# Rescheduling the mLSTM tail: deferred loads of the last output block and final gain, and splitting the per-pair output step into head gating and output multiply

A Trainium2 kernel in raw Bass, reviewed for correctness before it was run.

## The reference

~~~python
import jax, jax.numpy as jnp
from jax import lax
import numpy as np
D_MODEL = 1024
BATCH = 1
SEQ = 1024
DEPTH = 1
D_CONV = D_MODEL
CONV_A_WIDTH = 31
D_RNN = 1536
N_RNN_HEADS = 16
RNN_HEAD_DIM = D_RNN // N_RNN_HEADS
CONV_B_WIDTH = 4
LRU_C = 8.0
D_FF = 4 * D_MODEL
EPS = 1e-6
SPLITS = (D_CONV, D_CONV, D_RNN, D_RNN, D_MODEL, D_MODEL)
D_IN = sum(SPLITS)
def rms_norm(x, g):
    xf = x.astype(jnp.float32)
    y = xf * lax.rsqrt(jnp.mean(xf * xf, axis=-1, keepdims=True) + EPS)
    return (y * g.astype(jnp.float32)).astype(x.dtype)
def layer_norm(x, g, b):
    xf = x.astype(jnp.float32)
    mu = jnp.mean(xf, axis=-1, keepdims=True)
    xc = xf - mu
    y = xc * lax.rsqrt(jnp.mean(xc * xc, axis=-1, keepdims=True) + EPS)
    return (y * g.astype(jnp.float32) + b.astype(jnp.float32)).astype(x.dtype)
def causal_depthwise_conv(u, w, b):
    k = w.shape[0]
    y = lax.conv_general_dilated(
        u, w[:, None, :].astype(u.dtype), window_strides=(1,), padding=[(k - 1, 0)],
        dimension_numbers=("NWC", "WIO", "NWC"), feature_group_count=u.shape[-1])
    return y + b
def block_diag_linear(x, w, b):
    bsz, s, c = x.shape
    xh = x.reshape(bsz, s, N_RNN_HEADS, RNN_HEAD_DIM)
    y = jnp.einsum("bshi,hij->bshj", xh, w).reshape(bsz, s, c)
    return y + b
def rg_lru(x, w_a, b_a, w_x, b_x, lam):
    s = x.shape[1]
    r = jax.nn.sigmoid(block_diag_linear(x, w_a, b_a).astype(jnp.float32))
    i = jax.nn.sigmoid(block_diag_linear(x, w_x, b_x).astype(jnp.float32))
    log_a = -LRU_C * r * jax.nn.softplus(-lam.astype(jnp.float32))
    a = jnp.exp(log_a)
    mult = jnp.sqrt(-jnp.expm1(2.0 * log_a))
    is_start = (jnp.arange(s) == 0)[None, :, None]
    mult = jnp.where(is_start, 1.0, mult)
    bterm = mult * i * x.astype(jnp.float32)
    def combine(left, right):
        a_l, b_l = left
        a_r, b_r = right
        return a_r * a_l, a_r * b_l + b_r
    _, h = lax.associative_scan(combine, (a, bterm), axis=1)
    return h.astype(x.dtype)
def first_inputs(seed: int = 0) -> dict:
    key = jax.random.key(seed)
    ks = jax.random.split(key, 32)
    f32 = jnp.float32
    L = DEPTH
    def nrm(k, shape, scale):
        return jax.random.normal(k, shape, f32) * scale
    x = jax.random.normal(ks[0], (BATCH, SEQ, D_MODEL), f32)
    g_mix = 1.0 + nrm(ks[1], (L, D_MODEL), 0.02)
    w_in = nrm(ks[2], (L, D_MODEL, D_IN), D_MODEL ** -0.5)
    b_in = nrm(ks[3], (L, D_IN), 0.02)
    conv_a_w = nrm(ks[4], (L, CONV_A_WIDTH, D_CONV), CONV_A_WIDTH ** -0.5)
    conv_a_b = nrm(ks[5], (L, D_CONV), 0.02)
    ln_g = 1.0 + nrm(ks[6], (L, D_CONV), 0.02)
    ln_b = nrm(ks[7], (L, D_CONV), 0.02)
    w_a_out = nrm(ks[8], (L, D_CONV, D_MODEL), D_CONV ** -0.5)
    conv_b_w = nrm(ks[9], (L, CONV_B_WIDTH, D_RNN), CONV_B_WIDTH ** -0.5)
    conv_b_b = nrm(ks[10], (L, D_RNN), 0.02)
    w_rg_a = nrm(ks[11], (L, N_RNN_HEADS, RNN_HEAD_DIM, RNN_HEAD_DIM), RNN_HEAD_DIM ** -0.5)
    b_rg_a = nrm(ks[12], (L, D_RNN), 0.02)
    w_rg_x = nrm(ks[13], (L, N_RNN_HEADS, RNN_HEAD_DIM, RNN_HEAD_DIM), RNN_HEAD_DIM ** -0.5)
    b_rg_x = nrm(ks[14], (L, D_RNN), 0.02)
    a0 = jax.random.uniform(ks[15], (L, D_RNN), f32, 0.9, 0.999)
    s0 = a0 ** (1.0 / LRU_C)
    lam = jnp.log(s0) - jnp.log1p(-s0)
    w_b_out = nrm(ks[16], (L, D_RNN, D_MODEL), D_RNN ** -0.5)
    w_o = nrm(ks[17], (L, D_MODEL, D_MODEL), D_MODEL ** -0.5)
    g_mlp = 1.0 + nrm(ks[18], (L, D_MODEL), 0.02)
    w_1 = nrm(ks[19], (L, D_MODEL, D_FF), D_MODEL ** -0.5)
    w_2 = nrm(ks[20], (L, D_FF, D_MODEL), D_FF ** -0.5)
    g_final = 1.0 + nrm(ks[21], (D_MODEL,), 0.02)
    return {"x": x, "g_mix": g_mix, "w_in": w_in, "b_in": b_in,
            "conv_a_w": conv_a_w, "conv_a_b": conv_a_b, "ln_g": ln_g, "ln_b": ln_b,
            "w_a_out": w_a_out, "conv_b_w": conv_b_w, "conv_b_b": conv_b_b,
            "w_rg_a": w_rg_a, "b_rg_a": b_rg_a, "w_rg_x": w_rg_x, "b_rg_x": b_rg_x,
            "lam": lam, "w_b_out": w_b_out, "w_o": w_o, "g_mlp": g_mlp,
            "w_1": w_1, "w_2": w_2, "g_final": g_final}
def first_block(x, g_mix, w_in, b_in, conv_a_w, conv_a_b, ln_g, ln_b, w_a_out,
              conv_b_w, conv_b_b, w_rg_a, b_rg_a, w_rg_x, b_rg_x, lam, w_b_out,
              w_o, g_mlp, w_1, w_2, g_final):
    cuts = np.cumsum(SPLITS)[:-1].tolist()
    for l in range(DEPTH):
        h = rms_norm(x, g_mix[l])
        z = jnp.einsum("bsd,de->bse", h, w_in[l]) + b_in[l]
        va, ga, xb, gb, sa, sb = jnp.split(z, cuts, axis=-1)
        u = va * jax.nn.sigmoid(ga)
        u = causal_depthwise_conv(u, conv_a_w[l], conv_a_b[l])
        u = jax.nn.silu(layer_norm(u, ln_g[l], ln_b[l]))
        y_a = jnp.einsum("bsc,cd->bsd", u, w_a_out[l])
        v = causal_depthwise_conv(xb, conv_b_w[l], conv_b_b[l])
        v = rg_lru(v, w_rg_a[l], b_rg_a[l], w_rg_x[l], b_rg_x[l], lam[l])
        y_b = jnp.einsum("bsc,cd->bsd", v * jax.nn.gelu(gb), w_b_out[l])
        m = jax.nn.sigmoid(sa) * y_a + jax.nn.sigmoid(sb) * y_b
        x = x + jnp.einsum("bsd,de->bse", m, w_o[l])
        h = rms_norm(x, g_mlp[l])
        f = jnp.square(jax.nn.relu(jnp.einsum("bsd,df->bsf", h, w_1[l])))
        x = x + jnp.einsum("bsf,fd->bsd", f, w_2[l])
    return rms_norm(x, g_final)
CHUNK = 64
GROUP_W = 512
N_GROUPS = 3
D_MIX = N_GROUPS * GROUP_W
H_A = 4
DH_A = GROUP_W // H_A
CONV_K = 4
POOL_WINDOWS = (2, 4, 8, 16)
N_POOL = len(POOL_WINDOWS)
DC_B = GROUP_W // N_POOL
H_C = 4
DH_C = GROUP_W // H_C
N_MEM = 256
_SIZES = (2 * GROUP_W, GROUP_W, GROUP_W, GROUP_W, 2 * H_A, GROUP_W, GROUP_W, GROUP_W, GROUP_W)
N_IN = sum(_SIZES)
_OFFS = tuple(int(v) for v in np.cumsum(_SIZES)[:-1])
def rmsnorm(x, g):
    xf = x.astype(jnp.float32)
    y = xf * lax.rsqrt(jnp.mean(xf * xf, axis=-1, keepdims=True) + EPS)
    return (y * g.astype(jnp.float32)).astype(x.dtype)
def causal_dwconv(x, w, b):
    S = x.shape[1]
    xp = jnp.pad(x, ((0, 0), (CONV_K - 1, 0), (0, 0)))
    return b + sum(xp[:, j:j + S] * w[j] for j in range(CONV_K))
def mlstm_chunkwise(q, k, v, ig, logf):
    B, S, H, D = q.shape
    NC, L = S // CHUNK, CHUNK
    to_c = lambda a: a.reshape(B, NC, L, H, D).transpose(0, 3, 1, 2, 4)
    q, k, v = to_c(q), to_c(k), to_c(v)
    ig = ig.reshape(B, NC, L, H).transpose(0, 3, 1, 2)
    logf = logf.reshape(B, NC, L, H).transpose(0, 3, 1, 2)
    b = jnp.cumsum(logf, axis=-1)
    bL = b[..., -1]
    g = bL[..., None] - b + ig
    gmax = jnp.max(g, axis=-1)
    w = jnp.exp(g - gmax[..., None])
    kv_loc = jnp.einsum('bhcld,bhcle->bhcde', k * w[..., None], v)
    n_loc = jnp.einsum('bhcld,bhcl->bhcd', k, w)
    def step(carry, inp):
        C, n, m = carry
        kv_c, n_c, bL_c, gmax_c = inp
        m_new = jnp.maximum(bL_c + m, gmax_c)
        a = jnp.exp(bL_c + m - m_new)
        bc = jnp.exp(gmax_c - m_new)
        C_new = a[..., None, None] * C + bc[..., None, None] * kv_c
        n_new = a[..., None] * n + bc[..., None] * n_c
        return (C_new, n_new, m_new), (C, n, m)
    init = (jnp.zeros((B, H, D, D), jnp.float32), jnp.zeros((B, H, D), jnp.float32),
            jnp.zeros((B, H), jnp.float32))
    mv = lambda a: jnp.moveaxis(a, 2, 0)
    _, (C_prev, n_prev, m_prev) = lax.scan(step, init, (mv(kv_loc), mv(n_loc), mv(bL), mv(gmax)))
    C_prev = jnp.moveaxis(C_prev, 0, 2)
    n_prev = jnp.moveaxis(n_prev, 0, 2)
    m_prev = jnp.moveaxis(m_prev, 0, 2)
    causal = jnp.tril(jnp.ones((L, L), dtype=bool))
    dmat = jnp.where(causal, b[..., :, None] - b[..., None, :] + ig[..., None, :], -jnp.inf)
    inter = b + m_prev[..., None]
    m_t = jnp.maximum(inter, jnp.max(dmat, axis=-1))
    s = jnp.einsum('bhcld,bhcsd->bhcls', q, k) * jnp.exp(dmat - m_t[..., None])
    a_t = jnp.exp(inter - m_t)
    num = a_t[..., None] * jnp.einsum('bhcld,bhcde->bhcle', q, C_prev) + jnp.einsum('bhcls,bhcse->bhcle', s, v)
    den = a_t * jnp.einsum('bhcld,bhcd->bhcl', q, n_prev) + jnp.sum(s, axis=-1)
    h = num / jnp.maximum(jnp.abs(den), jnp.exp(-m_t))[..., None]
    return h.transpose(0, 2, 3, 1, 4).reshape(B, S, H, D)
def mlstm_branch(qk_raw, v, o, ig, fg, conv_w, conv_b, norm_g):
    B, S, _ = v.shape
    f32 = jnp.float32
    qk = jax.nn.silu(causal_dwconv(qk_raw, conv_w, conv_b))
    q, k = jnp.split(qk, 2, axis=-1)
    q = q.astype(f32).reshape(B, S, H_A, DH_A)
    k = k.astype(f32).reshape(B, S, H_A, DH_A) * (DH_A ** -0.5)
    vh = v.astype(f32).reshape(B, S, H_A, DH_A)
    h = mlstm_chunkwise(q, k, vh, ig.astype(f32), jax.nn.log_sigmoid(fg.astype(f32)))
    h = jax.nn.sigmoid(o.astype(f32)).reshape(B, S, H_A, DH_A) * h
    h = h * lax.rsqrt(jnp.mean(h * h, axis=-1, keepdims=True) + EPS)
    h = h * norm_g.astype(f32).reshape(H_A, DH_A)
    return h.reshape(B, S, GROUP_W).astype(v.dtype)
def pool_branch(u, w, scale):
    B, S, _ = u.shape
    uf = u.astype(jnp.float32).reshape(B, S, N_POOL, DC_B)
    cs = jnp.cumsum(uf, axis=1)
    t1 = jnp.arange(1, S + 1, dtype=jnp.float32)
    pooled = []
    for gi, win in enumerate(POOL_WINDOWS):
        c = cs[:, :, gi]
        lo = jnp.pad(c, ((0, 0), (win, 0), (0, 0)))[:, :S]
        cnt = jnp.minimum(t1, float(win))[None, :, None]
        pooled.append((c - lo) / cnt)
    p = (jnp.stack(pooled, axis=2) - uf).astype(u.dtype)
    y = jnp.einsum('bsgc,gcd->bsgd', p, w).reshape(B, S, GROUP_W)
    return y * scale
def mem_attn_branch(qc, mem, mem_norm_g, w_kv):
    B, S, _ = qc.shape
    mn = rmsnorm(mem, mem_norm_g)
    kv = mn @ w_kv
    km, vm = jnp.split(kv, 2, axis=-1)
    km = km.reshape(B, N_MEM, H_C, DH_C)
    vm = vm.reshape(B, N_MEM, H_C, DH_C)
    q = qc.reshape(B, S, H_C, DH_C)
    s = jnp.einsum('bshd,bmhd->bhsm', q, km).astype(jnp.float32) * (DH_C ** -0.5)
    p = jax.nn.softmax(s, axis=-1).astype(vm.dtype)
    return jnp.einsum('bhsm,bmhd->bshd', p, vm).reshape(B, S, GROUP_W)
def second_inputs(seed: int = 0) -> dict:
    key = jax.random.key(seed)
    ks = jax.random.split(key, 16)
    nrm = jax.random.normal
    f32 = jnp.float32
    x = nrm(ks[0], (BATCH, SEQ, D_MODEL), f32)
    mem = nrm(ks[1], (BATCH, N_MEM, D_MODEL), f32)
    norm_g = 1.0 + 0.1 * nrm(ks[2], (DEPTH, D_MODEL), f32)
    w_in = nrm(ks[3], (DEPTH, D_MODEL, N_IN), f32) * D_MODEL ** -0.5
    b_i = 0.1 * nrm(ks[4], (DEPTH, H_A), f32)
    b_f = jnp.linspace(3.0, 6.0, H_A, dtype=f32)[None, :] + 0.1 * nrm(ks[5], (DEPTH, H_A), f32)
    b_gates = jnp.concatenate([b_i, b_f], axis=-1)
    conv_w = nrm(ks[6], (DEPTH, CONV_K, 2 * GROUP_W), f32) * CONV_K ** -0.5
    conv_b = 0.02 * nrm(ks[7], (DEPTH, 2 * GROUP_W), f32)
    mlstm_norm_g = 1.0 + 0.1 * nrm(ks[8], (DEPTH, GROUP_W), f32)
    pool_w = nrm(ks[9], (DEPTH, N_POOL, DC_B, DC_B), f32) * DC_B ** -0.5
    pool_scale = 1.0 + 0.1 * nrm(ks[10], (DEPTH, GROUP_W), f32)
    mem_norm_g = 1.0 + 0.1 * nrm(ks[11], (DEPTH, D_MODEL), f32)
    w_mem_kv = nrm(ks[12], (DEPTH, D_MODEL, 2 * GROUP_W), f32) * D_MODEL ** -0.5
    w_out = nrm(ks[13], (DEPTH, D_MIX, D_MODEL), f32) * D_MIX ** -0.5
    final_norm_g = 1.0 + 0.1 * nrm(ks[14], (D_MODEL,), f32)
    return {"x": x, "mem": mem, "norm_g": norm_g, "w_in": w_in, "b_gates": b_gates,
            "conv_w": conv_w, "conv_b": conv_b, "mlstm_norm_g": mlstm_norm_g,
            "pool_w": pool_w, "pool_scale": pool_scale, "mem_norm_g": mem_norm_g,
            "w_mem_kv": w_mem_kv, "w_out": w_out, "final_norm_g": final_norm_g}
def second_block(x, mem, norm_g, w_in, b_gates, conv_w, conv_b, mlstm_norm_g, pool_w, pool_scale,
              mem_norm_g, w_mem_kv, w_out, final_norm_g):
    for l in range(DEPTH):
        h = rmsnorm(x, norm_g[l])
        proj = h @ w_in[l]
        qk_raw, v, o, z_a, gates, u, z_b, qc, z_c = jnp.split(proj, _OFFS, axis=-1)
        gates = gates + b_gates[l]
        ig, fg = gates[..., :H_A], gates[..., H_A:]
        y_a = mlstm_branch(qk_raw, v, o, ig, fg, conv_w[l], conv_b[l], mlstm_norm_g[l]) * jax.nn.silu(z_a)
        y_b = pool_branch(u, pool_w[l], pool_scale[l]) * jax.nn.silu(z_b)
        y_c = mem_attn_branch(qc, mem, mem_norm_g[l], w_mem_kv[l]) * jax.nn.silu(z_c)
        x = x + jnp.concatenate([y_a, y_b, y_c], axis=-1) @ w_out[l]
    return rmsnorm(x, final_norm_g)
def setup_inputs(seed=0):
    out = dict(first_inputs(seed))
    for name, value in second_inputs(seed + 1).items():
        if name != "x":
            out[name + "_2"] = value
    return out
def reference(
    x, g_mix, w_in, b_in, conv_a_w, conv_a_b, ln_g, ln_b, w_a_out, conv_b_w, conv_b_b, w_rg_a,
    b_rg_a, w_rg_x, b_rg_x, lam, w_b_out, w_o, g_mlp, w_1, w_2, g_final, mem_2, norm_g_2,
    w_in_2, b_gates_2, conv_w_2, conv_b_2, mlstm_norm_g_2, pool_w_2, pool_scale_2, mem_norm_g_2,
    w_mem_kv_2, w_out_2, final_norm_g_2,
):
    x = first_block(
        x, g_mix, w_in, b_in, conv_a_w, conv_a_b, ln_g, ln_b, w_a_out, conv_b_w, conv_b_b,
        w_rg_a, b_rg_a, w_rg_x, b_rg_x, lam, w_b_out, w_o, g_mlp, w_1, w_2, g_final,
    )
    return second_block(
        x, mem_2, norm_g_2, w_in_2, b_gates_2, conv_w_2, conv_b_2, mlstm_norm_g_2, pool_w_2,
        pool_scale_2, mem_norm_g_2, w_mem_kv_2, w_out_2, final_norm_g_2,
    )
_drawn_inputs = setup_inputs
def setup_inputs(seed=0):
    import zlib
    import numpy as np
    out = dict(_drawn_inputs(seed))
    spreads = {}
    factors = {'g_mix': 4.681,
     'conv_a_b': 3.622,
     'ln_g': 16.255,
     'ln_b': 26.858,
     'b_rg_a': 8.0,
     'b_rg_x': 8.0,
     'g_mlp': 3.041,
     'conv_b_2': 40.015,
     'mem_norm_g_2': 8.0,
     'mlstm_norm_g_2': 4.378,
     'pool_scale_2': 4.824}
    for name, (base, spread) in spreads.items():
        noise = np.random.default_rng([zlib.crc32(name.encode()), seed]).standard_normal(out[name].shape)
        drawn = base * np.exp(spread * noise) if base else spread * noise
        out[name] = __import__('jax').numpy.asarray(drawn.astype(out[name].dtype))
    for name, factor in factors.items():
        out[name] = (out[name] * factor).astype(out[name].dtype)
    return out
~~~

## The kernel before

This version passed the check below.

Parts that the change does not touch are left out, as marked.

~~~python
import concourse.bass as bass
from concourse import mybir
from contextlib import ExitStack
F32 = mybir.dt.float32
F32R = mybir.dt.float32r
ALU = mybir.AluOpType
ACT = mybir.ActivationFunctionType
P = 128
HALF = 512
KB = 1024
SEQ = 1024
D = 1024
D_RNN = 1536
HEADS, HEAD = 16, 96
TAPS_A, TAPS_B = 31, 4
LAG = 1
D_FF = 4096
EPS = 1e-6
LRU_C = 8.0
GROUP = 512
HD = 128
NH = GROUP // HD
TAPS_C = 4
N_MEM = 256
WINDOWS = (2, 4, 8, 16)
NT = SEQ // P
DT = D // P
BIG = 3.0e38
Z_VA, Z_GA, Z_XB, Z_GB, Z_SA, Z_SB = 0, D, 2 * D, 2 * D + D_RNN, 2 * D + 2 * D_RNN, 3 * D + 2 * D_RNN
Y_QK, Y_V, Y_O, Y_ZA = 0, 2 * GROUP, 3 * GROUP, 4 * GROUP
Y_G = 5 * GROUP
Y_U = Y_G + 2 * NH
Y_ZB, Y_QC, Y_ZC = Y_U + GROUP, Y_U + 2 * GROUP, Y_U + 3 * GROUP
PARAMS = [("g_mix", 8), ("b_in", 56), ("conv_a_b", 8), ("ln_g", 8), ("ln_b", 8), ("conv_b_b", 12),
# ... lines 35 to 37 left out
ROWS = sum(n for _, n in PARAMS)
assert ROWS == 4 * P
class Queue:
    def __init__(self, sem):
        self.sem, self.count, self.program = sem, 0, []
    def op(self, make, *waits, inc=True):
        self.program.append((list(flat(waits)), make, (self.sem, 1) if inc else None))
        self.count += inc
        return self.sem, self.count
    def dma(self, make, landing, *waits):
        landing.count += 16
        self.program.append((list(flat(waits)), make, (landing.sem, 16)))
        return landing.sem, landing.count
    def wait(self, *waits):
# ... lines 52 to 73 left out
def build_program(nc, A, out, stop=None):
    ctx = ExitStack()
    with ctx:
        sem = lambda name: ctx.enter_context(nc.semaphore(name))
# ... lines 78 to 112 left out
        C = lambda name, j: par[:, offsets[name] + j:offsets[name] + j + 1]
        CH = lambda name, j: parh[:, offsets[name] + j:offsets[name] + j + 1]
        banks = [ctx.enter_context(nc.psum_tensor(f"bank{i}", [P, HALF], F32)) for i in range(8)]
        NB = 7
# ... lines 117 to 136 left out
        def load(i):
            key, pieces, kt, cols, clear = plan[i]
            r, n = i % 2, kt * cols
            waits = [raw_free[r]]
            if clear:
                waits = [pool.op(lambda e: e.memset(raw[r][:], 0.0), waits)]
            view = raw[r][:, 0:n].rearrange("p (k c) -> p k c", k=kt)
            for where, src in pieces:
                got = sp.dma(lambda e, d=view[:, :, where[0]:where[1]], s=src: e.dma_start(d, s), raw_landed[r], waits)
            return got
        loads = {}
# ... lines 148 to 175 left out
        def product(target, terms, waits, start=True, stop=True):
            last = len(terms) - 1
            done = None
            for n, (lh, ll, rh, rl, tokens) in enumerate(terms):
                for m, (l, r) in enumerate(((lh, rh), (lh, rl), (ll, rh))):
                    first, end = start and n == 0 and m == 0, n == last and m == 2
                    done = pe.op(lambda e, l=l, r=r, a=first, b=end and stop: e.matmul(target, l, r, start=a, stop=b,
                                                                                skip_group_check=True),
                                 waits if n == 0 and m == 0 else [], tokens if m == 0 else [], inc=end)
            return done
        def pair(name, where, offset, n, width=SEQ):
            return ([sb(f"{name}_hi{i}", where, offset + 8 * width * i, [P, width], F32R) for i in range(n)],
                    [sb(f"{name}_lo{i}", where, offset + 8 * width * i + 4 * width, [P, width], F32R) for i in range(n)])
        cut = lambda half: slice(half * HALF, (half + 1) * HALF)
        def split_value(hi, lo, value, waits, over=()):
            a = act.op(lambda e: e.activation(hi, value, ACT.Copy), waits, list(over))
            b = dve.op(lambda e: e.tensor_tensor(lo, value, hi.bitcast(F32), ALU.subtract), a, waits, list(over))
            return [a, b]
        def outputs(key, kt, cols, rhs, tokens, consume, k0=0):
# ... lines 195 to 239 left out
        for t in range(NT):
# ... lines 241 to 243 left out
            normed.append(dve.op(lambda e, t=t: e.tensor_scalar(x_in[:, t, :], x_in[:, t, :], stat[:, t:t + 1], None,
                                                                ALU.mult), r))
        def evacuate_split(hi, lo, source, scale, waits):
            a = act.op(lambda e: e.activation(hi, source, ACT.Copy, scale=scale), waits)
            b = dve.op(lambda e: e.scalar_tensor_tensor(lo, source, scale, hi.bitcast(F32), ALU.mult, ALU.subtract), a, waits)
            return [a, b]
        for half in range(2):
# ... lines 251 to 262 left out
        NG, GT = D_RNN // (3 * P), 3
# ... lines 264 to 293 left out
        FC = D_FF // D
# ... lines 295 to 303 left out
        G = [sb(f"gelu{t}", "g", o + 4096 * t, [P, SEQ]) for t in range(GT)]; o += 4096 * GT
        vg = pair("vg", "g", o, GT); o += 8192 * GT
        T1, T2, T3 = (sb(f"lru{i}", "g", o + 4096 * i, [P, SEQ]) for i in range(3)); o += 3 * 4096
        PAD_B = TAPS_B - 1
        PAIRS = [(0, 0), (1, 0), (0, 1), (1, 1), (2, 1), (1, 2), (2, 2)]
# ... lines 309 to 326 left out
        NR = D_RNN // P
# ... lines 328 to 447 left out
        EDGE = [0, 4224 + 16 * 4096]
        uc = [sb(f"uc{j}", "g", 4224 + 4096 * j, [P, SEQ]) for j in range(DT)]
        sa = [sb(f"sa{j}", "g", 4224 + 4096 * (DT + j), [P, SEQ]) for j in range(DT)]
        PAD_A = TAPS_A - 1
# ... lines 452 to 539 left out
        def column_sums(tiles, got, rhs, width, col0=0):
            done = None
            for j in range(len(tiles)):
                for t in range(NT):
                    done = pe.op(lambda e, j=j, t=t: e.matmul(stat_bank[:, width * t:width * (t + 1)],
                                 tiles[j][:, t * P:(t + 1) * P], rhs(j), start=j == 0 and t == 0, stop=j == len(tiles) - 1,
                                 skip_group_check=True), got[j], stat_free[0] if j == 0 else [], inc=t == NT - 1)
            return done
# ... lines 548 to 567 left out
        for j in range(DT):
            s = act.op(lambda e, j=j: e.activation(sq[j % 2][:], uc[j][:], ACT.Square), centred[j], sq_read[j % 2], uc_got)
            for t in range(NT):
                done = pe.op(lambda e, j=j, t=t: e.matmul(stat_bank[:, t:t + 1], sq[j % 2][:, t * P:(t + 1) * P], ones[:, 0:1],
                             start=j == 0 and t == 0, stop=j == DT - 1, skip_group_check=True), s, stat_free[0] if j == 0 else [],
                             inc=t == NT - 1)
            sq_read[j % 2] = done
# ... lines 575 to 581 left out
        for half in range(2):
# ... lines 583 to 588 left out
            for j in range(DT + 1):
# ... lines 590 to 598 left out
                if j:
                    un_got[j - 1][half] = split_value(un[0][j - 1][:, cut(half)], un[1][j - 1][:, cut(half)], uc[j - 1][:, cut(half)],
                                                      [s_got[j - 1]], [h_last])
        mx = pair("mx", "g", 0, DT)
# ... lines 603 to 620 left out
        xcols = [sb(f"xcols{n}", "g", 64 * KB + 2048 * n, [P, NT // 2, P]) for n in range(2)]
        l_xc = [landing(f"xc{n}") for n in range(2)]
        xc_read = [gated, gated]
        squares = [sb(f"squares{n}", "g", 68 * KB + 2048 * n, [P, HALF]) for n in range(2)]
        squares_read = [gated, gated]
        def half_squares(j, half, rhs, width, buffer, over, got):
            s = act.op(lambda e: e.activation(buffer[:], x1[j][:, cut(half)], ACT.Square), got, over)
            for q in range(NT // 2):
                t = half * NT // 2 + q
                done = pe.op(lambda e, t=t, q=q: e.matmul(stat_bank[:, width * t:width * (t + 1)], buffer[:, q * P:(q + 1) * P], rhs,
                             start=j == 0 and t == 0, stop=j == DT - 1, skip_group_check=True), s,
                             stat_free[0] if j == 0 else [], inc=q == NT // 2 - 1)
            return done
        h2 = pair("h2", "h", 0, DT)
        h2_got = [[None, None] for _ in range(DT)]
        for j in range(DT):
            (hi, lo, wgot), slot = weights(("wo", j))
            for half in range(2):
                n = half
                got = sp.dma(lambda e, n=n, j=j, half=half: e.dma_start(xcols[n][:], x_rows[:, half * 4:half * 4 + 4, j * P:(j + 1) * P]),
                             l_xc[n], xc_read[n], uc_done)
                i, b, was = bank()
                terms = [(hi[:, k, :], lo[:, k, :], mx[0][k][:, cut(half)], mx[1][k][:, cut(half)], mx_got[k][half])
                         for k in range(DT)]
                split_free[slot] = product(b[:], terms, [was, wgot], stop=False)
# ... lines 646 to 664 left out
        def find_factor():
# ... lines 666 to 671 left out
            for half in range(2):
                i, b, done = spread(0, r, half)
                factor_got[half] = act.op(lambda e, b=b, half=half: e.activation(factor[:, cut(half)], b[:], ACT.Copy), done, xc_read)
                free[i] = [factor_got[half]]
        def scaled(hl, got, source, source_got, column, gain, r, over):
            held = [spread(column, r, half) for half in range(2)]
            for half, (i, b, done) in enumerate(held):
                for j in range(DT):
                    if j % 4 == 0:
                        yield
                    n, tt, was = temporary()
                    z = dve.op(lambda e, j=j, tt=tt, b=b, half=half: e.scalar_tensor_tensor(tt[:], source[j][:, cut(half)], gain(j), b[:],
                               ALU.mult, ALU.mult), done, was, source_got[j][half])
                    got[j][half] = split_value(hl[0][j][:, cut(half)], hl[1][j][:, cut(half)], tt[:], [z], over)
                    tmp_read[n] = got[j][half]
                free[i] = [z]
# ... lines 688 to 695 left out
        NM = N_MEM // P
# ... lines 697 to 699 left out
        km = sb("km", "g", 0, [P, NH, N_MEM])
        vm = sb("vm", "g", 4 * KB, [P, NM, GROUP])
        l_mem = landing("mem")
        sqm = [sb(f"sqm{n}", "h", 32 * KB + 4096 * n, [P, SEQ]) for n in range(2)]
        sqm_read = [None, None]
        w_in2, w_kv, w_out2 = A["w_in_2"][0], A["w_mem_kv_2"][0], A["w_out_2"][0]
        for c in range(2 * GROUP // P):
            need(("kv", c), w_kv, 0, DT, c * P, P)
        gate_cols = lambda c: w_in2[:, c:c + NH].rearrange("(k p) c -> p k c", p=P)
        plan.append((("gates",), [((0, NH), gate_cols(Y_G)), ((32, 32 + NH), gate_cols(Y_G + NH))], DT, P, True))
        for g in range(NH):
            need(("u", g), w_in2, 0, DT, Y_U + g * P, P)
            need(("zb", g), w_in2, 0, DT, Y_ZB + g * P, P)
            need(("pw", g), A["pool_w_2"][0, g], 0, 1, 0, P)
        for c in range(4):
            need(("ob", c), w_out2, GROUP, NH, c * 2 * P, 2 * P)
        for g in range(NH):
            need(("qc", g), w_in2, 0, DT, Y_QC + g * P, P)
            need(("zc", g), w_in2, 0, DT, Y_ZC + g * P, P)
        for c in range(4):
            need(("oc", c), w_out2, 2 * GROUP, NH, c * 2 * P, 2 * P)
        for j in range(2 * NH):
            need(("qk", j), w_in2, 0, DT, Y_QK + j * P, P)
        for g in range(NH):
            need(("v", g), w_in2, 0, DT, Y_V + g * P, P)
        for g in range(NH):
            need(("o", g), w_in2, 0, DT, Y_O + g * P, P)
        for g in range(NH):
            need(("za", g), w_in2, 0, DT, Y_ZA + g * P, P)
        for c in range(4):
            need(("oa", c), w_out2, 0, NH, c * 2 * P, 2 * P)
        def stat_tile(j, n_last, rhs, width, buffer, over, got):
            s = act.op(lambda e: e.activation(buffer[:], x1[j][:], ACT.Square), got, over)
            for t in range(NT):
                done = pe.op(lambda e, t=t: e.matmul(stat_bank[:, width * t:width * (t + 1)], buffer[:, t * P:(t + 1) * P], rhs,
                             start=j == 0 and t == 0, stop=j == n_last, skip_group_check=True), s,
                             stat_free[0] if j == 0 else [], gf_got, inc=t == NT - 1)
            return done
        def inner(j, half, b, done):
            n, tt, was = temporary()
            z = dve.op(lambda e: e.scalar_tensor_tensor(tt[:], b[:], 0.0, factor[:, cut(half)], ALU.max, ALU.mult), done, was,
                       factor_got[half])
            z2 = act.op(lambda e: e.activation(tt[:], tt[:], ACT.Square), z)
            ff_got[j][half] = split_value(ff[0][j][:, cut(half)], ff[1][j][:, cut(half)], tt[:], [z2], [ff_read[0]])
            tmp_read[n] = ff_got[j][half]
            return z
        for f in range(FC):
            for j in range(DT):
                if (f, j) == (0, 0):
                    first, held = turn[0], []
                    outputs(("w1", f, j), DT, P, h2, h2_got, lambda c, half, b, done: held.append((half, b, done)))
                    find_factor()
                    for half, b, done in held:
                        free[(first + half) % NB] = [inner(j, half, b, done)]
                else:
                    h2_last = outputs(("w1", f, j), DT, P, h2, h2_got, lambda c, half, b, done, j=j: inner(j, half, b, done))
            if f == FC - 1:
                mem_got = sp.dma(lambda e: e.dma_start(mem_in[:], A["mem_2"][0].rearrange("(t p) d -> p t d", p=P)), l_mem, h2_last)
            for j in range(DT):
                def take(c, half, b, done, j=j):
# ... lines 760 to 762 left out
                last = outputs(("w2", f, j), DT, P, ff, ff_got, take)
                if f == FC - 1 and j:
                    sqm_read[(j - 1) % 2] = stat_tile(j - 1, DT - 1, GF2[:, j - 1, :], 2, sqm[(j - 1) % 2], [sqm_read[(j - 1) % 2], h2_last],
                                                      x1_got[j - 1])
                if f == FC - 1 and j in (1, 2):
                    t = j - 1
                    s = act.op(lambda e, t=t: e.activation(mem_sq[:], mem_in[:, t, :], ACT.Square, accum_out=stat[:, 16 + t:17 + t]),
# ... lines 770 to 775 left out
        if stop == "first":
            l_out = landing("out")
            for j in range(DT):
                fin = sp.dma(lambda e, j=j: e.dma_start(out[j], x1[j][:]), l_out, x1_got[j])
            sp.wait(fin)
            finish(nc, ctx, pe, act, dve, pool, sp)
            return
        tmp[:] = [sb(f"tmp_2_{n}", "g", 64 * KB + 2048 * n, [P, HALF]) for n in range(4)]
# ... lines 784 to 810 left out
        for c in range(2 * NH):
            if c >= NH:
# ... lines 813 to 815 left out
                next(scaling, None)
            (hi, lo, wgot), slot = weights(("kv", c))
            i, b, was = bank()
            if c < NH:
                terms = [(hi[:, k, :], lo[:, k, :], mn[0][k][:], mn[1][k][:], mn_got[k]) for k in range(DT)]
                split_free[slot] = done = product(b[:, 0:N_MEM], terms, [was, wgot])
                km_got[c] = act.op(lambda e, c=c, b=b: e.activation(km[:, c, :], b[:, 0:N_MEM], ACT.Copy), done, ff_last)
                free[i] = [km_got[c]]
            else:
                for q in range(NM):
                    terms = [(mn[0][k][:, q * P:(q + 1) * P], mn[1][k][:, q * P:(q + 1) * P], hi[:, k, :], lo[:, k, :], mn_got[k])
                             for k in range(DT)]
                    split_free[slot] = done = product(b[:, q * P:(q + 1) * P], terms, [was, wgot])
# ... lines 829 to 841 left out
        bias = small[:, 80:82]
        l_bias = landing("bias")
        bias_got = sp.dma(lambda e: e.dma_start(bias[0:NH, 0:1], A["b_gates_2"][:, 0:NH].rearrange("l n -> n l")), l_bias)
        bias_got = sp.dma(lambda e: e.dma_start(bias[32:32 + NH, 0:1], A["b_gates_2"][:, NH:2 * NH].rearrange("l n -> n l")), l_bias)
        gate_evac = []
        def take(c, half, b, done):
# ... lines 848 to 854 left out
        R = lambda n: row[n][0:NH, :]
# ... lines 856 to 875 left out
        rows_dram = nc.dram_tensor("rows_dram", (2, NH, SEQ), F32).ap()
        mp_dram = nc.dram_tensor("mp_dram", (NH, NT), F32).ap()
        sz_dram = nc.dram_tensor("sz_dram", (NH, P, SEQ), F32).ap()
        l_rowout, l_mb, l_nb, l_mp = landing("rowout"), landing("mb"), landing("nb"), landing("mp")
        rows_out = [sp.dma(lambda e: e.dma_start(rows_dram[0], R(1)), l_rowout, m_row),
                    sp.dma(lambda e: e.dma_start(rows_dram[1], R(4)), l_rowout, nb_row),
                    sp.dma(lambda e: e.dma_start(mp_dram, mp4), l_rowout, m_row)][-1]
        mp_got = sp.dma(lambda e: e.dma_start(mprev[:].rearrange("p (h c) -> p h c", h=NH), mp_dram.partition_broadcast(P)), l_mp, rows_out)
        def silu2(dst, b, done, over, scratch, scratch_read):
            t = act.op(lambda e: e.activation(scratch, b, ACT.Tanh, scale=0.5), done, scratch_read)
# ... lines 886 to 895 left out
        PAD_U = 16
        uw = [sb(f"uw{n}", "g", 8 * KB + 4224 * n, [P, PAD_U + SEQ]) for n in range(3)]
        zb = sb("zb", "g", 8 * KB + 4224 * 3, [P, SEQ])
        yp = pair("yp", "g", 25 * KB, NH)
        l_rcnt = landing("rcnt")
        rcnt_got = sp.dma(lambda e: e.dma_start(rcnt[:], A["rcnt"]), l_rcnt)
        yp_got = [[None, None] for _ in range(NH)]
        uw_read = [dve.op(lambda e, n=n: e.memset(uw[n][:, 0:PAD_U], 0.0), kv_last) for n in range(3)]
        zb_read = [kv_last]
        for g, window in enumerate(WINDOWS):
# ... lines 906 to 940 left out
            outputs(("zb", g), DT, P, h3, h3_got, take)
            (hi, lo, wgot), slot = weights(("pw", g))
            held = []
            for half in range(2):
                i, b, was = bank()
                done = product(b[:], [(hi[:, 0, :], lo[:, 0, :], yp[0][g][:, cut(half)], yp[1][g][:, cut(half)], s)], [was, wgot])
                held.append((i, b, done))
            split_free[slot] = done
            zb_read = []
            for half, (i, b, done) in enumerate(held):
# ... lines 951 to 954 left out
                zb_read.append(t)
                yp_got[g][half] = split_value(yp[0][g][:, cut(half)], yp[1][g][:, cut(half)], tt[:], [t], [done])
                tmp_read[n] = yp_got[g][half]
        yp_last = add_outputs("ob", yp, yp_got)
# ... lines 959 to 964 left out
        SCALE = float(HD) ** -0.5
        qc_read = zc_read = pt_read = [uw_read, zb_read]
        pr_read, pr_got = [[uw_read, zb_read]] * (NT // 2), [None] * (NT // 2)
        for g in range(NH):
# ... lines 969 to 1010 left out
            for half in range(2):
# ... lines 1012 to 1019 left out
                zc_read.append(t)
                yc_got[g][half] = split_value(yc[0][g][:, cut(half)], yc[1][g][:, cut(half)], tt[:], [t], [yp_last])
                tmp_read[n] = yc_got[g][half]
            pt_read = done
# ... lines 1024 to 1030 left out
        PAD_C = TAPS_C - 1
        work_read = [[dve.op(lambda e, n=n: e.memset(work[n][:, 0:PAD_C], 0.0), before)] for n in range(2)]
        q_got, k_got = [None] * NH, [None] * NH
        for j in range(2 * NH):
            dst = (q_all if j < NH else k_all)[:, j % NH, :]
            evac, w0 = [], work[0]
            def take(c, half, b, done, w0=w0):
                evac.append(act.op(lambda e: e.activation(w0[:, PAD_C + half * HALF:PAD_C + (half + 1) * HALF], b[:], ACT.Copy), done,
                                   work_read[0]))
                return evac[-1]
            outputs(("qk", j), DT, P, h3, h3_got, take)
            t = evac
            for m in range(TAPS_C):
# ... lines 1044 to 1046 left out
                else:
                    t = dve.op(lambda e, w=w, s=s, dst=dst: e.scalar_tensor_tensor(dst, s, w, dst, ALU.mult, ALU.add), t)
            work_read[0] = [t]
            s = act.op(lambda e, dst=dst: e.activation(work[1][:, PAD_C:PAD_C + SEQ], dst, ACT.Tanh), t, work_read[1])
            t = dve.op(lambda e, dst=dst: e.scalar_tensor_tensor(dst, work[1][:, PAD_C:PAD_C + SEQ], 1.0, dst, ALU.add, ALU.mult), s)
            work_read[1] = [t]
            if j >= NH:
                t = dve.op(lambda e, dst=dst: e.tensor_scalar(dst, dst, SCALE, None, ALU.mult), t)
            (q_got if j < NH else k_got)[j % NH] = t
        v_got = []
        for g in range(NH):
            w0, evac, n = work[g % 2], [], g % 2
            def take(c, half, b, done, w0=w0):
                evac.append(act.op(lambda e: e.activation(w0[:, cut(half)], b[:], ACT.Copy), done, work_read[n]))
                return evac[-1]
            outputs(("v", g), DT, P, h3, h3_got, take)
            for half in range(2):
# ... lines 1064 to 1069 left out
                free[i] = [v_got[-1]]
            work_read[n] = [done]
        o_got = []
        for g in range(NH):
# ... lines 1074 to 1076 left out
            outputs(("o", g), DT, P, h3, h3_got, take)
        l_sz, l_szin = landing("sz"), landing("szin")
        sz_out = None
        for g in range(NH):
            w0, n, parts = work[g % 2], g % 2, []
            def take(c, half, b, done, w0=w0):
                t = act.op(lambda e: e.activation(w0[:, cut(half)], b[:], ACT.Tanh, scale=0.5), done, work_read[n])
                parts.append(dve.op(lambda e: e.scalar_tensor_tensor(w0[:, cut(half)], w0[:, cut(half)], 1.0, b[:], ALU.add, ALU.mult), t))
                return parts[-1]
            h3_last = outputs(("za", g), DT, P, h3, h3_got, take)
            sz_out = sp.dma(lambda e, g=g, w0=w0: e.dma_start(sz_dram[g], w0[:, 0:SEQ]), l_sz, parts)
            work_read[n] = [sz_out]
        NP, PAIR = NT // 2, 2 * P
        both = lambda p: slice(p * PAIR, (p + 1) * PAIR)
        mb = sb("mb", "h", 0, [P, NH, SEQ])
        nb = sb("nb", "h", 16 * KB, [P, NH, SEQ])
        mb_got, nb_got, wa_got = [], [], []
        for p in range(NP):
            mb_got.append(sp.dma(lambda e, p=p: e.dma_start(mb[:, :, both(p)], rows_dram[0, :, both(p)].partition_broadcast(P)),
                                 landing(f"mb{p}"), h3_last, rows_out))
            nb_got.append(sp.dma(lambda e, p=p: e.dma_start(nb[:, :, both(p)], rows_dram[1, :, both(p)].partition_broadcast(P)),
                                 landing(f"nb{p}"), h3_last, rows_out))
        o = 32 * KB
        buf = {}
        for name in ("dec", "qa", "pts", "kts"):
            for n in range(2):
                buf[name, n] = sb(f"{name}{n}", "h", o, [P, NH, P]); o += 2048
        dens = sb("dens", "h", o, [P, NH, P]); o += 2048
        sqs = sb("sqs", "h", o, [P, NH, P]); o += 2048
        ones_sq = sb("ones_sq", "h", o, [P, P]); o += 512
        mean_sq = sb("mean_sq", "h", o, [P, P]); o += 512
        x3 = [sb(f"x3_{n}", "h", o + 4096 * n, [P, D]) for n in range(2)]
        state = sb("state", "g", 64 * KB, [P, NH, P])
        nstate = sb("nstate", "g", 66 * KB, [P, 8])
        grow = sb("grow", "g", 66 * KB + 64, [P, D])
        sz = sb("sz", "g", 16 * KB, [P, NH, SEQ])
        ya_hi = sb("ya_hi", "g", 32 * KB, [P, NP, NH, PAIR], F32R)
        ya_lo = sb("ya_lo", "g", 0, [P, NH, SEQ], F32R)
        ones_got = dve.op(lambda e: e.memset(ones_sq[:], 1.0), h3_last)
        mean_got = dve.op(lambda e: e.memset(mean_sq[:], 1.0 / HD), h3_last)
        l_grow = landing("grow")
        grow_got = sp.dma(lambda e: e.dma_start(grow[:], A["final_norm_g_2"].partition_broadcast(P)), l_grow, sz_out, work_read)
        last_blocks = [weights(("oa", c))[0] for c in range(3)]
        last_raw = sb("last_raw", "h", o, [P, NH, PAIR])
        last_hi, last_lo = (sb(f"last_{n}", "raw", 4096 * m, [P, NH, PAIR], F32R) for m, n in enumerate(("hi", "lo")))
        t = sp.dma(lambda e: e.dma_start(last_raw[:], w_out2[0:GROUP, 3 * PAIR:4 * PAIR].rearrange("(k p) c -> p k c", p=P)),
                   landing("last_raw"), h3_last)
        t = split_value(last_hi[:], last_lo[:], last_raw[:], [t], raw_free)
        last_blocks.append((last_hi, last_lo, t))
        last_split = t
        xc_view = xcol[:].rearrange("p (c h) -> p h c", h=NH)
        w_view, a_view = wcol[:].rearrange("p (h c) -> p h c", h=NH), acol[:].rearrange("p (h c) -> p h c", h=NH)
        mp_view = mprev[:].rearrange("p (h c) -> p h c", h=NH)
        flat2 = lambda t: t[:].rearrange("p h t -> p (h t)")
        read = {k: [] for k in buf}
        dens_read, sqs_read = [None], [None]
        state_got, state_read = [[]], [sz_out, work_read]
        ready_front, v2_got, sn_got, keys_read, values_read = [None] * NT, [None] * NT, [None] * NT, [None] * NT, [None] * NT
        def front(c):
            n, p, tok = c % 2, c // 2, slice(c * P, (c + 1) * P)
            mbc = mb[:, :, tok]
            dec, qa, pts, kts = (buf[name, n] for name in ("dec", "qa", "pts", "kts"))
            if c % 2 == 0:
                cs, ends = slice(c, c + 2), mb[:, :, c * P + P - 1:(c + 2) * P:P]
                t = dve.op(lambda e: e.tensor_tensor(w_view[:, :, cs], xc_view[:, :, cs], ends, ALU.subtract), mb_got[p], xcol_got)
                w = act.op(lambda e: e.activation(w_view[:, :, cs], w_view[:, :, cs], ACT.Exp), t)
                t = dve.op(lambda e: e.tensor_tensor(a_view[:, :, cs], mp_view[:, :, cs], ends, ALU.subtract), mb_got[p], mp_got)
                wa_got.append([w, act.op(lambda e: e.activation(a_view[:, :, cs], a_view[:, :, cs], ACT.Exp), t)])
            t = dve.op(lambda e: e.tensor_tensor(dec[:], mask[:].unsqueeze(1).broadcast_to([P, NH, P]), mbc, ALU.subtract),
                       mask_got, mb_got[p], read["dec", n])
            for g in range(NH):
                dec_got = act.op(lambda e, g=g: e.activation(dec[:, g, :], dec[:, g, :], ACT.Exp, bias=xcol[:, c * NH + g:c * NH + g + 1]),
                                 t, xcol_got)
            i, b, was = bank()
            for g in range(NH):
                done = pe.op(lambda e, g=g: e.matmul(b[:, g * P:(g + 1) * P], k_all[:, g, tok], q_all[:, g, tok], start=True,
                                                     stop=True), was, q_got, k_got, inc=g == NH - 1)
# ... lines 1154 to 1171 left out
        def back(c):
# ... lines 1173 to 1202 left out
            read["kts", n] = [done]
            values_read[c] = done
            updates = []
            for g in range(NH):
                if c == 0:
                    updates.append(dve.op(lambda e, g=g: e.tensor_copy(state[:, g, :], b3[:, g * P:(g + 1) * P]), done, state_read))
                    updates.append(dve.op(lambda e, g=g: e.tensor_copy(nstate[:, g:g + 1], stat_bank[:, g:g + 1]), done, state_read))
                else:
                    col = acol[:, g * NT + c:g * NT + c + 1]
                    updates.append(dve.op(lambda e, g=g, col=col: e.scalar_tensor_tensor(state[:, g, :], state[:, g, :], col,
                                   b3[:, g * P:(g + 1) * P], ALU.mult, ALU.add), done, wa_got[p], state_got[0]))
                    updates.append(dve.op(lambda e, g=g, col=col: e.scalar_tensor_tensor(nstate[:, g:g + 1], nstate[:, g:g + 1], col,
                                   stat_bank[:, g:g + 1], ALU.mult, ALU.add), done, wa_got[p], state_got[0]))
            free[i] = [updates]
            state_got[0] = updates
            stat_free[0] = [updates]
            t = act.op(lambda e: e.activation(dens[:], nb[:, :, tok], ACT.Exp), nb_got[p], dens_read[0])
            s = act.op(lambda e: e.activation(sqs[:], o_view, ACT.Square), sn, sqs_read[0])
            a = act.op(lambda e: e.activation(b2[:], b2[:], ACT.Abs), den_done)
            t = dve.op(lambda e: e.tensor_tensor(flat2(dens), b2[:], flat2(dens), ALU.max), t, a)
            free[den_i] = [t]
            t = act.op(lambda e: e.activation(dens[:], dens[:], ACT.Square, scale=2.0 * EPS ** 0.5), t)
            i, b4, was = bank()
            done = pe.op(lambda e: e.matmul(b4[:], mean_sq[:], flat2(sqs), start=True, stop=True), was, s, mean_got)
            sqs_read[0] = done
            v2 = dve.op(lambda e: e.tensor_tensor(q_all[:, :, tok], b4[:].rearrange("p (h t) -> p h t", h=NH), dens[:], ALU.add), done, t,
                        keys_read[c], qa_got)
            free[i] = [v2]
            dens_read[0] = v2
            v2_got[c], sn_got[c] = v2, sn
        l_out = landing("out")
        out_rows = out.rearrange("b (t p) d -> p (b t) d", p=P)
        sz_got, sums_got, x3_read, stores = [None] * NP, [None] * NT, [last_split, last_split], []
        part = small[:, 120:120 + 2 * NT].rearrange("p (t c) -> p t c", c=2)
        l_szs = [l_szin] + [landing(f"szin{p}") for p in range(1, NP)]
        def gate_load(p):
            sz_got[p] = sp.dma(lambda e: e.dma_start(sz[:, :, both(p)], sz_dram[:, :, both(p)].rearrange("h p t -> p h t")), l_szs[p],
                               sz_out, keys_read[2 * p], keys_read[2 * p + 1])
        def norm_rows(p):
            v = stat[:, 2 * p:2 * p + 2]
            t = dve.op(lambda e: e.tensor_tensor(v, part[:, 2 * p:2 * p + 2, 0], part[:, 2 * p:2 * p + 2, 1], ALU.add), sums_got[2 * p],
                       sums_got[2 * p + 1])
            r = rstd_of(slice(2 * p, 2 * p + 2), 1.0 / D, t)
            for t in (2 * p, 2 * p + 1):
                z = dve.op(lambda e, t=t: e.scalar_tensor_tensor(x3[t % 2][:], x3[t % 2][:], stat[:, t:t + 1], grow[:], ALU.mult,
                                                                 ALU.mult), r, grow_got)
                stores.append(sp.dma(lambda e, t=t: e.dma_start(out_rows[:, t, :], x3[t % 2][:]), l_outs[t % 2], z))
                x3_read[t % 2] = stores[-1]
        l_outs = [l_out, landing("out1")]
        def rows_of(p):
            ov, hi, lo = o_all[:, :, both(p)], ya_hi[:, p, :, :], ya_lo[:, :, both(p)]
            qv = q_all[:, :, both(p)]
            t = act.op(lambda e: e.activation(qv, qv, ACT.Sqrt), v2_got[2 * p:2 * p + 2])
            t = dve.op(lambda e: e.reciprocal(qv, qv), t)
            for g in range(NH):
                t = dve.op(lambda e, g=g: e.scalar_tensor_tensor(ov[:, g, :], ov[:, g, :], CH("mlstm_norm_g_2", g), qv[:, g, :], ALU.mult,
                                                                 ALU.mult), t, sn_got[2 * p:2 * p + 2])
            t = dve.op(lambda e: e.tensor_tensor(ov, ov, sz[:, :, both(p)], ALU.mult), t, sz_got[p])
            ya_got = split_value(hi, lo, ov, [t], [values_read[2 * p:2 * p + 2]])
            for t in (2 * p, 2 * p + 1):
                half, tok, own = t // 4, slice(t * P, (t + 1) * P), slice((t % 2) * P, (t % 2 + 1) * P)
                row_got = []
                for m in range(2):
                    i, b, was = bank()
                    for c in (2 * m, 2 * m + 1):
                        whi_c, wlo_c, w_got = last_blocks[c]
                        terms = [(hi[:, g, own], ya_lo[:, g, tok], whi_c[:, g, :], wlo_c[:, g, :], ya_got) for g in range(NH)]
                        product(b[:, (c % 2) * PAIR:(c % 2 + 1) * PAIR], terms, [was, w_got],
                                start=c % 2 == 0, stop=False)
                    for q in range(4):
                        j = 4 * m + q
                        done = pe.op(lambda e, q=q, j=j, b=b, tok=tok: e.matmul(b[:, q * P:(q + 1) * P], y1[j][:, tok], ident[:],
                                     start=False, stop=q == 3, skip_group_check=True), y1_got[j][half], inc=q == 3)
                    a = act.op(lambda e, b=b, m=m, t=t: e.activation(x3[t % 2][:, m * HALF:(m + 1) * HALF], b[:], ACT.Copy), done,
                               x3_read[t % 2])
                    a = act.op(lambda e, b=b, m=m, t=t: e.activation(b[:], b[:], ACT.Square, accum_out=part[:, t, m:m + 1]), a)
                    row_got.append(a)
                    free[i] = [a]
                sums_got[t] = row_got
        front(0)
        for c in range(NT):
            if c + 1 < NT:
                front(c + 1)
                if c % 2 == 0:
                    gate_load(c // 2)
            back(c)
            if c % 2 == 0 and c >= 2:
                if c >= 4:
                    norm_rows(c // 2 - 2)
                rows_of(c // 2 - 1)
        norm_rows(NP - 2)
        rows_of(NP - 1)
        norm_rows(NP - 1)
        sp.wait(stores[-2:])
        finish(nc, ctx, pe, act, dve, pool, sp)
def finish(nc, ctx, pe, act, dve, pool, sp):
    block = ctx.enter_context(nc.Block())
    block.sync(lambda e: sp.play(e))
    block.tensor(lambda e: pe.play(e))
    block.scalar(lambda e: act.play(e))
    block.vector(lambda e: dve.play(e))
    block.gpsimd(lambda e: pool.play(e))
def kernel(**inputs):
    import numpy as np
    import concourse.bacc as bacc
    from concourse.bass_utils import run_bass_kernel_spmd
    nc = bacc.Bacc("TRN2", target_bir_lowering=False, num_devices=1)
    arrays, A = {}, {}
    tokens = np.arange(P)
    rcnt = np.ones((P, 16 * NH), np.float32)
    for g, w in enumerate(WINDOWS):
        rcnt[:, 16 * g:16 * g + w] = w / np.arange(1, w + 1, dtype=np.float32)
    constants = {"ident": np.eye(P, dtype=np.float32),
                 "mask": np.where(tokens[:, None] <= tokens[None, :], 0.0, -1.0e30).astype(np.float32),
                 "rcnt": rcnt}
    for name, a in [*inputs.items(), *constants.items()]:
        a = np.ascontiguousarray(a)
        arrays[f"in_{name}"] = a
        A[name] = nc.dram_tensor(f"in_{name}", a.shape, mybir.dt.from_np(a.dtype), kind="ExternalInput").ap()
    out = nc.dram_tensor("out_0", (1, SEQ, D), F32, kind="ExternalOutput").ap()
# ... lines 1323 to 1326 left out
~~~

## The change

The change shortens the critical path at the end of the second block. The load and split of the fourth output-weight block and the load of the final gain move out of the prologue into `late_loads`, issued once chunk 0 is through, and the unused fourth `oa` entry leaves the weight plan. `rows_of` becomes `gate_heads`, which runs on the scalar and vector engines right after the second chunk of a pair, and `multiply_out`, whose matmuls run one chunk later. The tensor engine should then find its operands ready instead of waiting for the gating chain.

~~~diff
--- before.py
+++ after.py
@@ -725,9 +725,9 @@
         for g in range(NH):
             need(("o", g), w_in2, 0, DT, Y_O + g * P, P)
         for g in range(NH):
             need(("za", g), w_in2, 0, DT, Y_ZA + g * P, P)
-        for c in range(4):
+        for c in range(3):
             need(("oa", c), w_out2, 0, NH, c * 2 * P, 2 * P)
         def stat_tile(j, n_last, rhs, width, buffer, over, got):
             s = act.op(lambda e: e.activation(buffer[:], x1[j][:], ACT.Square), got, over)
             for t in range(NT):
@@ -1113,18 +1113,20 @@
         ya_hi = sb("ya_hi", "g", 32 * KB, [P, NP, NH, PAIR], F32R)
         ya_lo = sb("ya_lo", "g", 0, [P, NH, SEQ], F32R)
         ones_got = dve.op(lambda e: e.memset(ones_sq[:], 1.0), h3_last)
         mean_got = dve.op(lambda e: e.memset(mean_sq[:], 1.0 / HD), h3_last)
-        l_grow = landing("grow")
-        grow_got = sp.dma(lambda e: e.dma_start(grow[:], A["final_norm_g_2"].partition_broadcast(P)), l_grow, sz_out, work_read)
         last_blocks = [weights(("oa", c))[0] for c in range(3)]
         last_raw = sb("last_raw", "h", o, [P, NH, PAIR])
         last_hi, last_lo = (sb(f"last_{n}", "raw", 4096 * m, [P, NH, PAIR], F32R) for m, n in enumerate(("hi", "lo")))
-        t = sp.dma(lambda e: e.dma_start(last_raw[:], w_out2[0:GROUP, 3 * PAIR:4 * PAIR].rearrange("(k p) c -> p k c", p=P)),
-                   landing("last_raw"), h3_last)
-        t = split_value(last_hi[:], last_lo[:], last_raw[:], [t], raw_free)
-        last_blocks.append((last_hi, last_lo, t))
-        last_split = t
+        late = {}
+        def late_loads():
+            t = sp.dma(lambda e: e.dma_start(last_raw[:], w_out2[0:GROUP, 3 * PAIR:4 * PAIR].rearrange("(k p) c -> p k c", p=P)),
+                       landing("last_raw"), h3_last)
+            late["gain"] = sp.dma(lambda e: e.dma_start(grow[:], A["final_norm_g_2"].partition_broadcast(P)), landing("grow"), sz_out,
+                                  work_read)
+            t = split_value(last_hi[:], last_lo[:], last_raw[:], [t], raw_free)
+            last_blocks.append((last_hi, last_lo, t))
+            x3_read[:] = t, t
         xc_view = xcol[:].rearrange("p (c h) -> p h c", h=NH)
         w_view, a_view = wcol[:].rearrange("p (h c) -> p h c", h=NH), acol[:].rearrange("p (h c) -> p h c", h=NH)
         mp_view = mprev[:].rearrange("p (h c) -> p h c", h=NH)
         flat2 = lambda t: t[:].rearrange("p h t -> p (h t)")
@@ -1231,9 +1233,9 @@
             dens_read[0] = v2
             v2_got[c], sn_got[c] = v2, sn
         l_out = landing("out")
         out_rows = out.rearrange("b (t p) d -> p (b t) d", p=P)
-        sz_got, sums_got, x3_read, stores = [None] * NP, [None] * NT, [last_split, last_split], []
+        sz_got, sums_got, x3_read, stores = [None] * NP, [None] * NT, [None, None], []
         part = small[:, 120:120 + 2 * NT].rearrange("p (t c) -> p t c", c=2)
         l_szs = [l_szin] + [landing(f"szin{p}") for p in range(1, NP)]
         def gate_load(p):
             sz_got[p] = sp.dma(lambda e: e.dma_start(sz[:, :, both(p)], sz_dram[:, :, both(p)].rearrange("h p t -> p h t")), l_szs[p],
@@ -1244,22 +1246,24 @@
                        sums_got[2 * p + 1])
             r = rstd_of(slice(2 * p, 2 * p + 2), 1.0 / D, t)
             for t in (2 * p, 2 * p + 1):
                 z = dve.op(lambda e, t=t: e.scalar_tensor_tensor(x3[t % 2][:], x3[t % 2][:], stat[:, t:t + 1], grow[:], ALU.mult,
-                                                                 ALU.mult), r, grow_got)
+                                                                 ALU.mult), r, late["gain"])
                 stores.append(sp.dma(lambda e, t=t: e.dma_start(out_rows[:, t, :], x3[t % 2][:]), l_outs[t % 2], z))
                 x3_read[t % 2] = stores[-1]
         l_outs = [l_out, landing("out1")]
-        def rows_of(p):
+        def gate_heads(p):
             ov, hi, lo = o_all[:, :, both(p)], ya_hi[:, p, :, :], ya_lo[:, :, both(p)]
             qv = q_all[:, :, both(p)]
             t = act.op(lambda e: e.activation(qv, qv, ACT.Sqrt), v2_got[2 * p:2 * p + 2])
             t = dve.op(lambda e: e.reciprocal(qv, qv), t)
             for g in range(NH):
                 t = dve.op(lambda e, g=g: e.scalar_tensor_tensor(ov[:, g, :], ov[:, g, :], CH("mlstm_norm_g_2", g), qv[:, g, :], ALU.mult,
                                                                  ALU.mult), t, sn_got[2 * p:2 * p + 2])
             t = dve.op(lambda e: e.tensor_tensor(ov, ov, sz[:, :, both(p)], ALU.mult), t, sz_got[p])
-            ya_got = split_value(hi, lo, ov, [t], [values_read[2 * p:2 * p + 2]])
+            return split_value(hi, lo, ov, [t], [values_read[2 * p:2 * p + 2]])
+        def multiply_out(p, ya_got):
+            hi = ya_hi[:, p, :, :]
             for t in (2 * p, 2 * p + 1):
                 half, tok, own = t // 4, slice(t * P, (t + 1) * P), slice((t % 2) * P, (t % 2 + 1) * P)
                 row_got = []
                 for m in range(2):
@@ -1285,14 +1289,19 @@
                 front(c + 1)
                 if c % 2 == 0:
                     gate_load(c // 2)
             back(c)
-            if c % 2 == 0 and c >= 2:
-                if c >= 4:
+            if c == 0:
+                late_loads()
+            if c % 2 == 1:
+                if c >= 5:
                     norm_rows(c // 2 - 2)
-                rows_of(c // 2 - 1)
+                heads = gate_heads(c // 2)
+                waiting = (c // 2, heads)
+            elif c >= 2:
+                multiply_out(*waiting)
         norm_rows(NP - 2)
-        rows_of(NP - 1)
+        multiply_out(*waiting)
         norm_rows(NP - 1)
         sp.wait(stores[-2:])
         finish(nc, ctx, pe, act, dve, pool, sp)
 def finish(nc, ctx, pe, act, dve, pool, sp):
~~~

## The check

The check is the build for the chip, then a run in the instruction-level simulator with its race detector on. The run must end, and the outputs must be finite and agree with the reference within bounds. The ways it can end:

A. it passes
B. a data race: two accesses to the same memory (SBUF, PSUM or DRAM) that nothing orders, a PSUM bank conflict among them
C. a semaphore race: a wait that different increments can meet, or an increment or clear that is not ordered with a wait and can change what the wait sees
D. deadlock or hang: instructions wait on each other for ever, whether the build finds the cycle, the simulator stops, or the run times out
E. NaN or inf turns up in an output or on the way
F. wrong values: finite, but they differ from the reference by more than the check allows
G. a read of memory that was never written or still holds another tile's data, or an access out of bounds
H. the build refuses the kernel: no space, an operand or instruction that the hardware rules do not allow, or a check of the builder such as low-precision accumulation
I. the chip stops the program with an error

## The review, before the run

**x3, the row buffers (least trusted).** There are two tiles, indexed `x3[t % 2]`, so a pair's rows 2p and 2p+1 fill both. `multiply_out(p)` must therefore follow `norm_rows(p-1)`. The calls with NT=8 and NP=4 are:

- Before: rows_of(0) at c=2; norm_rows(0), rows_of(1) at c=4; norm_rows(1), rows_of(2) at c=6; then norm_rows(2), rows_of(3), norm_rows(3).
- After: multiply_out(0) at c=2; multiply_out(1) at c=4; norm_rows(0) at c=5; multiply_out(2) at c=6; norm_rows(1) at c=7; then norm_rows(2), multiply_out(3), norm_rows(3).

The condition `if c >= 5: norm_rows(c // 2 - 2)` is one pair late. At odd c it should be `c >= 3` with `c // 2 - 1`.

**Consequence in values.** At c=4, `multiply_out(1)` copies rows 2 and 3 over rows 0 and 1. Its wait is `x3_read[t % 2]`, which still holds the token from `late_loads`, so nothing stops it. `norm_rows(0)` then scales rows 2 and 3 by the statistics of rows 0 and 1 and stores them as output rows 0 and 1. Output pair 1 receives pair 2's data. Pair 2 receives data already normalised once. Only pair 3 comes out right. All values are finite.

**Consequence in ordering.**
- At c=5 the vector engine has already waited, in `back(5)`, on the `Abs` activation. That op is later in the scalar queue than the copies of `multiply_out(1)`, so that overwrite is ordered.
- `multiply_out(2)` waits for the stores of `norm_rows(0)` through `x3_read`, so that is ordered too.
- After c=7, `norm_rows(1)` issues stores that read x3[0] and x3[1]. `norm_rows(2)` then scales both tiles in place with no `multiply_out` between them.
- The waits of that in-place op are `r, late["gain"]`. `r` leads back to `sums_got[4]` and `sums_got[5]`, scalar ops from c=6. Only `gate_heads(3)` lies between, and it waits on `v2_got`, `sn_got`, `sz_got[3]` and `values_read`. Nothing waits on `l_outs`.
- The store's read and the vector write are therefore unordered. The Trainium skill's page "DMA: Bandwidth & Descriptors" says that the full completion count is the ordering a kernel author has, and the vector engine never waits for it here.
- A race detector should report this during the run, before any output is compared.

**Late loads.** `last_raw` shares bytes with x3[0]. `x3_read[:] = t, t` guards the first row write, and `late_loads` runs at c=0, before the first `multiply_out` at c=2. `last_blocks[3]` and `late["gain"]` both exist before use. `last_hi` and `last_lo` still wait on `raw_free`, and the new schedule shows no `weights` call after the three `oa` blocks. Safe.

**Sync queue.** The late DMAs sit behind `gate_load(0)`, which waits on `keys_read[0]` and `keys_read[1]`. `gate_load(0)` was already called before `back(0)`, so those tokens come from `front(0)` and `front(1)`. Scalar and vector work for both precedes the late split in their queues. No cycle.

**Weight plan.** Only three `oa` blocks were ever fetched through `weights`. Dropping the fourth removes a possible prefetch. The prefetch code is not shown, but earlier plans also had an end, so a bound is likely.

**gate_heads.** It writes only columns of `both(p)` in `q_all`, `o_all`, `ya_lo` and block p of `ya_hi`. It waits on both chunks' `v2_got`, `sn_got`, `values_read` and on `sz_got[p]`. Running it one chunk earlier loses no needed wait.

**PSUM.** `gate_heads` takes no bank. `multiply_out` asks for banks at the same points as before, so the rotation and `free[i]` are unchanged. Accumulation flags are untouched.

**Semaphores.** On `l_outs[0]` the stores of rows 2 and 4 may be in flight together. The next wait is for the total of 48, which needs every increment. `sp.wait(stores[-2:])` also waits for totals.

**Shapes and numerics.** `multiply_out` rebuilds `hi` from `ya_hi[:, p, :, :]` and reads `ya_lo[:, g, tok]`. The slices and dtypes are unchanged.

A 1%, B 71%, C 2%, D 1%, E 1%, F 21%, G 1%, H 2%, I 0%

Forecast: B.

## The result

The version failed with a data race.

~~~text
RaceCondition: Single-core race (core 0)
WRITE(x3_0_317) without proper synchronization with prior op READ(x3_0_317) that updates landed_out to 32, but this WRITE only waited on landed_out >= 16. The prior op is SDMA packets on HWDGE queue of SP (qSPDynamicHW) engines 0,1,2,3,4,5,6,7,8,9,10,11,12,13,14,15 (#369 on engine 0).
Prior Instruction I-1164 :  SP DMACopy wait:S[dve_done]>=1641 out=[dt.float32@out_0_set+262144:[[1024, 128], [1, 1024]]] in=[dt.float32@x3_0_317_set:[[1024, 128], [1, 1024]]] queue=qSPDynamicHW mode=Copy oob_is_err=True cce_op=AluOpType.bypass single_packet=False ant_dge_precooked=True  update:S[landed_out]+=16
Current Instruction I-18869 : DVE TensorScalarPtr wait:S[dve_done]>=1652 out=[dt.float32@x3_0_317_set:[[1024, 128], [1, 1024]]] in=[dt.float32@x3_0_317_set:[[1024, 128], [1, 1024]], dt.float32@stat_55_set+4:[[32, 128], [1, 1]], dt.float32@grow_321_set:[[1024, 128], [1, 1024]]] op0=AluOpType.mult reverse0=False op1=AluOpType.mult reverse1=False apply_transpose=False is_tensor_scalar_addr=False is_scalar_tensor_tensor=True is_tensor_tensor_scan=False negate_second_output=False  update:S[dve_done]++1
~~~

## The repair

A later version passed the same check. Against the failing version:

~~~diff
--- before.py
+++ after.py
@@ -1287,25 +1287,24 @@
         for c in range(NT):
             if c + 1 < NT:
                 front(c + 1)
                 if c % 2 == 0:
                     gate_load(c // 2)
             back(c)
             if c == 0:
                 late_loads()
             if c % 2 == 1:
-                if c >= 5:
-                    norm_rows(c // 2 - 2)
+                if c >= 3:
+                    norm_rows(c // 2 - 1)
                 heads = gate_heads(c // 2)
                 waiting = (c // 2, heads)
             elif c >= 2:
                 multiply_out(*waiting)
-        norm_rows(NP - 2)
         multiply_out(*waiting)
         norm_rows(NP - 1)
         sp.wait(stores[-2:])
         finish(nc, ctx, pe, act, dve, pool, sp)
 def finish(nc, ctx, pe, act, dve, pool, sp):
     block = ctx.enter_context(nc.Block())
     block.sync(lambda e: sp.play(e))
     block.tensor(lambda e: pe.play(e))
     block.scalar(lambda e: act.play(e))
~~~

## Which parts matter

Each of these was run through the same check:

- only the part of the repair at lines 1296 to 1297 (from `if c >= 5:`) of the failing version: failed with a data race, as before
- only the part of the repair at lines 1302 to 1302 (from `norm_rows(NP - 2)`) of the failing version: produced NaN or inf ("output 0 (1, 1024, 1024): relative error nan (under 2e-2 is asked for); farthest at (0, 512, 0): nan for 1.1487839221954346; 262144 of 1048576 elements are not finite")

## Why

**The fault.** `x3` holds two tiles, chosen by `x3[t % 2]`, so one pair of token tiles fills both. `multiply_out(p)` writes them. `norm_rows(p)` then scales them in place and stores them. A sound order alternates the two calls for each p.

The changed loop ran `norm_rows` at odd c under `if c >= 5:` with `norm_rows(c // 2 - 2)`. That index fitted the old place, at even c just before `rows_of(c // 2 - 1)`. At odd c the multiply that went before is already pair `c // 2 - 1`. The calls come out as:

- c=2: multiply_out(0); c=4: multiply_out(1)
- c=5: norm_rows(0); c=6: multiply_out(2)
- c=7: norm_rows(1), then gate_heads(3)
- after the loop: norm_rows(2), multiply_out(3), norm_rows(3)

`norm_rows(1)` and `norm_rows(2)` have no `multiply_out` between them. Of the ops that write these tiles after a store, only the row copies in `multiply_out` wait for it, through `x3_read[t % 2]`. The scaling in `norm_rows` waits for `r, late["gain"]` alone.

**The message.** The prior op writes `out_0_set+262144`. 262144 / 1024 = row 256, which is tile t=2, so it is the store of `norm_rows(1)` from x3[0]. It is the second store on `landed_out` (t=0 gave 16), hence "updates landed_out to 32". The current op reads `stat_55_set+4`, column 4, so it is t=4 in `norm_rows(2)`.

The vector engine knows `landed_out >= 16` because `multiply_out(2)` waited for the store of t=0 and `sums_got[4]` follows from it. Nothing it waits for before this op brings it to 32.

The counts agree. From `dve_done` 1641 to 1652 there are eleven vector ops: the scaling of t=3, seven in `gate_heads(3)`, the add in `norm_rows(2)`, and two left for `rstd_of`, whose body is left out.

**The repair.** `if c >= 3:` with `norm_rows(c // 2 - 1)` gives norm_rows(0), (1), (2) at c=3, 5, 7, each after its own multiply and before the next. Deleting the trailing `norm_rows(NP - 2)` removes what would then be a second norm_rows(2). Both are needed, as the runs show.

- The index change alone still raced. norm_rows(2) runs at c=7 and again after the loop, so x3 is scaled a second time with no multiply between.
- The deletion alone ended in NaN. norm_rows(2) is then never called, so tiles 4 and 5 are never stored. That is 256 × 1024 = 262144 elements from row 512 on; the count is the one reported, and the point reported, (0, 512, 0), is the first of them.

Together they cure the order rather than silence the check. A wait on `x3_read` inside `norm_rows` should remove this race (not run), but would keep the wrong rows described below.

The second partial run reported no race, although multiply_out(1) still overwrote rows 0 and 1 before norm_rows(0). That overwrite is ordered, so it is a value fault only.

The repair leaves `late_loads`, the `oa` plan of three blocks and the split into `gate_heads` and `multiply_out` as they were, and the version passes. They are not the cause.

**Not settled.** No run compared a complete finite output with the displaced rows, so wrong values in pairs 0, 1 and 2 are read from the code only. The text of the race in the first partial run is not printed.

## On a chip

Yes: by the code's order, pairs 0 to 2 would be stored from the wrong or twice-scaled rows whatever the timing. The race could also mix scaled bytes into a store in flight, since the Trainium skill's "DMA: Bandwidth & Descriptors" makes the completion semaphore the ordering and the vector engine does not wait for it. Whether the store would still be reading when that write arrives is not shown.

## The review in hindsight

The forecast was right in letter, cause and place. The step that decided it was writing out the calls for each c and finding that "`norm_rows(2)` then scales both tiles in place with no `multiply_out` between them". Checking the waits of that op as `r, late["gain"]` then closed the case. The tool names the same tile and the same pair of instructions, with the earlier store known only to 16, as the review's trace of `x3_read` implies.

There is one real flaw. The review said that at odd c the condition "should be `c >= 3` with `c // 2 - 1`" and stopped there. It had listed the trailing norm_rows(2) in its own schedule, but did not say that this call becomes a duplicate under the corrected index. The run of that part alone still raced, so the correction as stated was incomplete. Listing the calls once more under the new condition would have shown norm_rows(2) twice in a row.

Its claim that the early overwrite by multiply_out(1) is ordered agrees with the second partial run, which reported no race.

## What to carry to other kernels

When a pipelined step moves to another trip of a loop, list the producer and consumer calls over every trip and in the epilogue, and check that each use of a shared buffer lies between its own write and the next. If the buffer is guarded only at its usual writer, look for any other op that writes it in place, because two consumers in a row then meet no wait. Correct the loop index and the epilogue together: here each alone failed, one with a race and one with rows that were never stored. A clean race report does not show that the right rows are in the buffer.
